# A change to a kernel

A Trainium2 kernel in raw Bass. Each change is traced through the code before it is run; then its result is given, and at the end why.

## The inputs

From the reference program:

~~~python
D_MODEL = 2048
BATCH = 1
SEQ = 512
DEPTH = 2
N_EVEN = (DEPTH + 1) // 2
N_ODD = DEPTH // 2
RMS_EPS = 1e-6
DA_HEADS = 8
DA_QK_DIM = 64
DA_V_DIM = 2 * DA_QK_DIM
DA_WIDTH = DA_HEADS * DA_V_DIM
DA_QK_WIDTH = DA_HEADS * 2 * DA_QK_DIM
DA_QBLOCK = 128
GD_HEADS = 8
GD_DK = 128
GD_DV = 128
GD_WIDTH = GD_HEADS * GD_DV
GD_QKV = 2 * GD_HEADS * GD_DK + GD_WIDTH
GD_CONV = 4
GD_CHUNK = 64
EVEN_MIX = DA_WIDTH + GD_WIDTH
EV_A_END = 2 * DA_QK_WIDTH + 2 * DA_WIDTH
EV_SPLITS = (DA_QK_WIDTH, 2 * DA_QK_WIDTH, 2 * DA_QK_WIDTH + DA_WIDTH, EV_A_END, EV_A_END + GD_QKV, EV_A_END + GD_QKV + GD_WIDTH, EV_A_END + GD_QKV + GD_WIDTH + GD_HEADS)
EVEN_IN = EV_A_END + GD_QKV + GD_WIDTH + 2 * GD_HEADS
SW_HEADS = 32
SW_KV_HEADS = 4
SW_GROUP = SW_HEADS // SW_KV_HEADS
SW_HEAD_DIM = 64
SW_WIDTH = SW_HEADS * SW_HEAD_DIM
SW_KV_WIDTH = SW_KV_HEADS * SW_HEAD_DIM
SW_WINDOW = 128
ODD_SPLITS = (SW_WIDTH, SW_WIDTH + SW_KV_WIDTH, SW_WIDTH + 2 * SW_KV_WIDTH)
def setup_inputs(seed: int = 0) -> dict:
    key = jax.random.key(seed)
    ks = jax.random.split(key, 21)
    f32 = jnp.float32
    d = D_MODEL
    def nrm(k, shape, s):
        return jax.random.normal(k, shape, f32) * s
    dt = jnp.exp(jax.random.uniform(ks[14], (N_EVEN, GD_HEADS), f32, math.log(1e-3), math.log(1e-1)))
    return {
        'x': nrm(ks[0], (BATCH, SEQ, d), 1.0),
        'c': nrm(ks[1], (BATCH, d), 1.0),
        'norm_w': 1.0 + nrm(ks[2], (DEPTH, d), 0.02),
        'ada_w': nrm(ks[3], (DEPTH, d, 3 * d), 0.5 * d ** -0.5),
        'ada_b': nrm(ks[4], (DEPTH, 3 * d), 0.02),
        'ev_w_in': nrm(ks[5], (N_EVEN, d, EVEN_IN), d ** -0.5),
        'ev_w_out': nrm(ks[6], (N_EVEN, EVEN_MIX, d), EVEN_MIX ** -0.5),
        'ev_lam_q1': nrm(ks[7], (N_EVEN, DA_QK_DIM), 0.1),
        'ev_lam_k1': nrm(ks[8], (N_EVEN, DA_QK_DIM), 0.1),
        'ev_lam_q2': nrm(ks[9], (N_EVEN, DA_QK_DIM), 0.1),
        'ev_lam_k2': nrm(ks[10], (N_EVEN, DA_QK_DIM), 0.1),
        'ev_diff_norm': 1.0 + nrm(ks[11], (N_EVEN, DA_V_DIM), 0.02),
        'ev_conv_w': nrm(ks[12], (N_EVEN, GD_CONV, GD_QKV), GD_CONV ** -0.5),
        'ev_A_log': jnp.log(jax.random.uniform(ks[13], (N_EVEN, GD_HEADS), f32, 1.0, 16.0)),
        'ev_dt_bias': dt + jnp.log(-jnp.expm1(-dt)),
        'ev_delta_norm': 1.0 + nrm(ks[15], (N_EVEN, GD_DV), 0.02),
        'od_w_in': nrm(ks[16], (N_ODD, d, ODD_IN), d ** -0.5),
        'od_w_out': nrm(ks[17], (N_ODD, SW_WIDTH, d), SW_WIDTH ** -0.5),
        'od_sinks': nrm(ks[18], (N_ODD, SW_HEADS), 0.5),
        'final_norm_w': 1.0 + nrm(ks[19], (d,), 0.02),
    }
def setup_inputs(seed=0):
    import zlib
    import numpy as np
    out = dict(_drawn_inputs(seed))
    spreads = {}
    factors = {'norm_w': 8.0,
     'ada_b': 3.316,
     'ev_lam_q1': 64.0,
     'ev_lam_k1': 64.0,
     'ev_lam_q2': 8.0,
     'ev_lam_k2': 8.0,
     'ev_diff_norm': 8.0,
     'ev_A_log': 3.03,
     'ev_delta_norm': 8.0,
     'od_sinks': 64.0,
     'final_norm_w': 8.382}
    for name, (base, spread) in spreads.items():
        noise = np.random.default_rng([zlib.crc32(name.encode()), seed]).standard_normal(out[name].shape)
        drawn = base * np.exp(spread * noise) if base else spread * noise
        out[name] = jnp.asarray(drawn.astype(out[name].dtype))
    for name, factor in factors.items():
        out[name] = (out[name] * factor).astype(out[name].dtype)
    return out
~~~

## The kernel

This version passes the check below. Parts that the changes do not touch are left out, as marked.

~~~python
from contextlib import ExitStack
import numpy as np
import concourse.bass as bass
from concourse import mybir
F32 = mybir.dt.float32
F32R = mybir.dt.float32r
ALU = mybir.AluOpType
ACT = mybir.ActivationFunctionType
AX = mybir.AxisListType.X
P = 128
D = 2048
T = 512
# ... lines 13 to 21 left out
N_EARLY = 5
# ... lines 23 to 28 left out
CONST_PARTS = [("ident", 128), ("ones", 128), ("tri", 128), ("lev", 5 * 32), ("neg", 128),
               ("id32", 32), ("quad", 2), ("dist0", 512), ("slope0", 8), ("slope1", 32), ("sel", 2), ("part", 64), ("spread", 128), ("nbias", 2)]
# ... lines 31 to 41 left out
def constants():
# ... lines 43 to 45 left out
    c["ones"] = np.ones((P, P))
# ... lines 47 to 61 left out
    c["spread"] = np.broadcast_to(p[:, None] % 32 == 0, (P, P))
# ... lines 63 to 72 left out
def build(nc, t, debug=None):
    ctx = ExitStack()
    with ctx:
        def sb(name, shape, dt=F32, where=ctx):
            return where.enter_context(nc.sbuf_tensor(name, shape, dt))
        def sem(name):
            return ctx.enter_context(nc.semaphore(name))
        mov_hi = sb("mov_hi", [P, KC * T], F32R)
        mov_lo = sb("mov_lo", [P, KC * T], F32R)
        res = sb("res", [P, KC * T])
# ... lines 83 to 86 left out
        ADA_W = 512
        ada_t = sb("ada_t", [P, 4 * ADA_W])
        ada_acc = sb("ada_acc", [P, ADA_W])
# ... lines 90 to 93 left out
        silu_c = sb("silu_c", [P, KC])
# ... lines 95 to 105 left out
        def con(name, rows=slice(0, P)):
            a, w = CONST_AT[name]
            return const[rows, a:a + w]
        ident = con("ident")
        ones = con("ones")
        ph = ExitStack()
        x_in = [sb(f"x_in{i}", [P, 4 * ADA_W], where=ph) for i in range(2)]
# ... lines 113 to 116 left out
        ada_row = sb("ada_row", [P, ADA_W], where=ph)
        ada_x = sb("ada_x", [P, 4 * ADA_W], where=ph)
        ada_q = [ada_t[:], x_in[0][:], x_in[1][:], ada_x[:]]
# ... lines 120 to 141 left out
        S = sb("S", [P, P], where=l0)
# ... lines 143 to 190 left out
        SA0, SA1, TR, OA, GO, GW = bank[2:8]
# ... lines 192 to 194 left out
        w_pack, w_early, ada_first, ada_late = t["w_pack"], t["w_early"], t["ada_first"], t["ada_late"]
        in_par = sem("in_par")
        in_const = sem("in_const")
        in_x = [sem(f"in_x{q}") for q in range(4)]
        tanh_c = sem("tanh_c")
        silu_c_ok = sem("silu_c_ok")
# ... lines 201 to 206 left out
        hn_ok = sem("hn_ok")
        hi_ok = sem("hi_ok")
        lo_ok = sem("lo_ok")
        modA_ok = sem("modA_ok")
        in_ada_p = [sem(f"in_ada_p{i}") for i in range(4)]
# ... lines 212 to 217 stand in the diff
        ada_col_out = sem("ada_col_out")
        in_ada = [sem(f"in_ada{i}") for i in range(2)]
        ada_used = sem("ada_used")
        ada_sum = sem("ada_sum")
        ada_out = sem("ada_out")
# ... lines 223 to 226 left out
        v_step = sem("v_step")
# ... lines 228 to 329 left out
        def wait(eng, s, v):
            if v > 0:
                eng.wait_ge(s, v)
# ... lines 333 to 355 left out
        lev = lambda l: con("lev")[:, 32 * l:32 * l + 32].unsqueeze(1).to_broadcast([P, 4, 32])
# ... lines 357 to 363 left out
        def silu_n(h, k):
            early = h < N_EARLY
            return N_EARLY + 5 * h - min(h, N_EARLY) + {"before": 0, "k": 1, "q": 2, "z3": 2 if early else 3, "v": 3 if early else 4,
                                                        "z7": 4 if early else 5}[k]
# ... lines 368 to 387 left out
        SC1 = ((SA0, SA1), (GW, OA))
# ... lines 389 to 399 left out
        def _(sp):
            sp.dma_start(params[:], t["params"]).then_inc(in_par, 16)
            sp.dma_start(const[:], t["consts0"]).then_inc(in_par, 16)
            sp.dma_start(res[:, 0:4 * T], t["x_t"][0]).then_inc(in_x[0], 16)
            def load_w(it, m, n0):
                if it * m + n0 < 2:
                    sp.wait_ge(wle_ok, 7 + n0)
                wait(sp, w_lo_ok, it * (4 * m) + 4 * (n0 - 1))
# ... lines 408 to 435 stand in the diff
            def head_loads(h):
                for c in range(NC0):
                    if (h, c) in AT0 and not (c == 0 and h == 0):
                        load_w(0, 0, AT0[h, c] + 1)
                    ada_pair(8 * h + c)
                    if c == 3 and h == 0:
                        sp.wait_ge(grow_ok, 1)
                        sp.dma_start(g_spill[:, :], kd[0:NH0, :]).then_inc(g_spilled, 16)
                        sp.wait_ge(g_spilled, 16)
                    if c == 5 and h < NH0 - 1:
                        sp.wait_ge(qg_ok, h + 1)
                        sp.dma_start(gB[:], g_spill[h + 1:h + 2, :].to_broadcast([P, T])).then_inc(in_g, 16)
            for h in range(NH0):
                head_loads(h)
            def out_loads(i, n0, nxt, xr_, base, last, ahead=0):
                for c in range(2):
                    wait(sp, res_ok, i * 2 + (base + c - 1))
                    n = 2 * i + c
                    sp.dma_start(xr_[c][:, 0:T], x_spill[n] if base else t["x_t"][n // 4, :, n % 4 * T:n % 4 * T + T])\
# ... lines 455 to 460 left out
            def out_stores(i):
                for c in range(2):
                    sp.wait_ge(res_ok, i * 2 + (c + 1))
                    sp.dma_start(x_spill[bass.ds(i * 2 + c, 1), :, :].rearrange("a p t -> (a p) t"),
                                 res[:, bass.ds(i * (2 * T) + c * T, T)]).then_inc(spilled, 16)
# ... lines 466 to 469 left out
            sp.wait_ge(dy_ok, NH0)
# ... lines 471 to 480 left out
            sp.dma_start(dist1[:], t["consts1"]).then_inc(in_kv, 16)
            load_w(0, 0, N_L1)
            for c in range(2):
                sp.wait_ge(kvf_ok, c + 1)
                sp.dma_start(k_spill[c * P:(c + 1) * P, :], kv_f[:]).then_inc(k_out, 16)
                sp.wait_ge(k_out, 16 * (c + 1))
            sp.wait_ge(k_out, 32)
            def group_loads(g):
                for c in range(1, 9):
                    if c == 2:
                        wait(sp, s1_ok, g * GH)
                        for r in range(2):
                            sp.dma_start(kcur[R[r], P:P + T],
# ... lines 494 to 499 left out
            sp.wait_ge(spilled, 16 * 16)
            load_w(0, 2, N_OUT1 + 1)
            load_w(0, 2, N_OUT1 + 2)
            sp.wait_ge(y1_ok, 4 * NG1)
# ... lines 504 to 507 left out
            def store(p, a, b):
                t0, t1 = PARTS[p]
                sp.dma_start(t["out"][:, KC * t0 + a * (t1 - t0):KC * t0 + b * (t1 - t0)], out_part(p, a, b)).then_inc(stored, 16)
            for p in range(2):
                for n, (a, b) in enumerate(OUT_D):
                    sp.wait_ge(fo_ok, p * (KC - N_POOL) + b - N_POOL)
                    store(p, a, b)
                    sp.wait_ge(po_ok, p * N_POOL + OUT_P[n][1])
                    store(p, *OUT_P[n])
            sp.wait_ge(stored, 2 * 16 * (len(OUT_D) + len(OUT_P)))
        @block.tensor
        def _(pe):
            mm = nc.tensor.matmul
            def proj_slot(n0, m, it, s, free=None, first=None, order=range(KC), done=None):
# ... lines 522 to 526 left out
                elif order is LATE:
                    pe.wait_ge(w_lo_ok, 4 * n0 + max(order[2 * s], order[2 * s + 1]) // 4 + 1)
                elif s % 2 == 0:
# ... lines 530 to 535 left out
                    mm(PJ[r], w_hi[r][:, ks], mov_hi[:, kt], start=(j == 0), stop=False)
                    mm(PJ[r], w_hi[r][:, ks], mov_lo[:, kt], start=False, stop=False)
                    ins = mm(PJ[r], w_lo[r][:, ks], mov_hi[:, kt], start=False, stop=(j == KC - 1))
                if s == SLOTS - 1:
                    ins.then_inc(proj, 1)
                if done is not None:
# ... lines 542 to 558 stand in the diff
                if part == 0:
                    pe.wait_ge(wle_ok, e + 1)
                if part % 2 == 0:
                    pe.wait_ge(lo_ok, k + 1)
                kt = slice(k * T, k * T + T)
                for b in range(part % 2 * 3, part % 2 * 3 + 3):
                    ks = slice((kk * NB_E + b) * P, (kk * NB_E + b) * P + P)
                    mm(EARLY[b], w_hi[e % 2][:, ks], mov_hi[:, kt], start=(k == 0), stop=False)
                    mm(EARLY[b], w_hi[e % 2][:, ks], mov_lo[:, kt], start=False, stop=False)
                    ins = mm(EARLY[b], w_lo[e % 2][:, ks], mov_hi[:, kt], start=False, stop=(k == KC - 1))
                    if k == KC - 1 or (part == 3 and b == NB_E - 1):
                        ins.then_inc(proj_e, 1)
            pe.wait_ge(in_par, 32)
            pe.wait_ge(zero_ok, 1)
# ... lines 573 to 591 stand in the diff
            def gates_turn():
                pe.wait_ge(ba_sb, 1)
                pe.wait_ge(silu_ok, 4)
                for i in range(TT):
                    ins = nc.tensor.transpose(TR[:, i * P:i * P + P], ba_f[:, i * P:i * P + P], ident)
                ins.then_inc(ba_up, 1)
            def gates_sums():
                pe.wait_ge(gates_ok, 1)
                g_all = gate_g[:].rearrange("p t h -> p (t h)")
                for j, m in enumerate((con("tri"), sums[:, 0:P], sums[:, P:2 * P], ones, sums[:, 2 * P:3 * P])):
                    mm(OA[:, 32 * j:32 * j + 32], m, g_all, start=True, stop=True)
                for i in range(TT):
                    ins = mm(TR[0:NH0, i * P:i * P + P], gate_g[:, i, :], con("tri"), start=True, stop=True)
                ins.then_inc(gsum, 1)
            def all_sums(before, h):
# ... lines 607 to 611 left out
                for q, buf in enumerate((tmpK, tmpQ, tA, pa[1])):
                    if (h, before)[q // 2] is not None:
                        ins = mm(SA0[Q[q], :], con("part")[:, 32 * (q // 2):32 * (q // 2) + 32], buf[:], start=True, stop=True,
                                 tile_position=(0, 32 * q))
                ins.then_inc(sums_ok, 1)
            def all_spread(before, h):
# ... lines 618 to 621 left out
                for q, out in enumerate((SA0, SA1, TR, GW)):
                    if (h, before)[q // 2] is not None:
                        ins = mm(out, con("spread", Q[q]), tmpK[Q[q], :], start=True, stop=True, tile_position=(32 * q, 0))
                ins.then_inc(spread_ok, 1)
            def g_rows():
                pe.wait_ge(gB_ok, 1)
                for i in range(TT):
                    ins = mm(GW[:, i * P:i * P + P], gB[:, i * P:i * P + P], con("tri"), start=True, stop=True)
# ... lines 630 to 637 left out
            def k_tokens(h):
                wait(pe, grn_ok, h)
# ... lines 640 to 648 left out
            def blocks(out_ap, lhs, rhs):
                for i in range(TT):
                    for q in range(4):
                        c = slice(32 * i, 32 * i + 32)
                        ins = mm(out_ap[Q[q], c], lhs(q, i, c), rhs(q, i, c), start=True, stop=True, tile_position=(32 * q, 32 * q))
# ... lines 654 to 656 left out
            def inverse_first(h):
                settle()
                pe.wait_ge(xt0_ok, h + 1)
                blocks(SA0[:, P:2 * P], lambda q, i, c: XX[Q[q], 1, c], lambda q, i, c: con("id32", Q[q])).then_inc(x1_ok, 1)
# ... lines 661 to 671 left out
            def last_y(h):
                settle()
                pe.wait_ge(xlast_ok, h + 1)
                for i in range(TT):
                    for q in (0, 2):
                        c = slice(32 * i, 32 * i + 32)
                        ins = mm(SA0[Q[q + 1], c], MT[Q[q], i, 32:64], XX[Q[q], 0, c], start=True, stop=True,
                                 tile_position=(32 * q, 32 * q + 32))
                ins.then_inc(y_ok, 1)
            def last_z(h):
                settle()
                pe.wait_ge(yev_ok[5], h + 1)
                for i in range(TT):
                    c = slice(32 * i, 32 * i + 32)
                    for q in (0, 2):
                        mm(SA1[Q[q], P + 32 * i:P + 32 * i + 32], Y[Q[q + 1], c], XX[Q[q + 1], 1, c], start=True, stop=True,
                           tile_position=(32 * q + 32, 32 * q))
                for i in range(TT):
                    c = slice(32 * i, 32 * i + 32)
                    ins = mm(SA1[Q[1], c], XX[Q[1], 1, c], Y[Q[1], c], start=True, stop=True, tile_position=(32, 32))
# ... lines 692 to 719 left out
            def scan_a(h, c):
                pe.wait_ge(S_ok, h * 3 + c)
                mm(GW[:, 0:P], WT[:, c, :], S[:], start=True, stop=True).then_inc(ws_ok, 1)
            def scan_b(h, c):
                cc = slice(c * P, c * P + P)
                if c == 0:
                    wait(pe, gy_ok, h)
# ... lines 727 to 733 left out
                if c < TT - 1:
                    ins = mm(GW[:, P:2 * P], kd[:, cc], new, start=True, stop=True)
# ... lines 736 to 761 left out
            def values(h):
                pe.wait_ge(ATev_ok, h * 4 + 4)
                pe.wait_ge(ada_out, h + 1)
                for b in range(TT):
                    for j in range(b + 1):
                        a = (b * (b + 1) // 2 + j) * P
                        ins = mm(OA[:, b * P:b * P + P], vtok[:, j, :], AT[:, a:a + P], start=(j == 0), stop=(j == b))
                ins.then_inc(pv_ok, 1)
            def ada_stage(b, out):
                pe.wait_ge(ada_used, 16 * (b + 1))
                wait(pe, ada_out, b)
                for j in range(4):
                    for q in range(4):
                        ins = mm(out[Q[q], j:j + 1], ada_acc[:, j * P + 32 * q:j * P + 32 * q + 32], ones[:, 0:1], start=True, stop=True,
                                 tile_position=(0, 32 * q))
                ins.then_inc(ada_sum, 1)
            def head_ada(h):
# ... lines 779 to 782 left out
                ada_stage(h, OA)
# ... lines 784 to 838 left out
            def row_sums(stage, osq_):
                pe.wait_ge(acc_ok, (KC - 2) * (stage + 1))
                mm(TR, ones, (sqa0, sqa1)[stage][:], start=True, stop=False)
                if stage == 0:
                    ada_stage(B_OUT0 + 3, OA)
                pe.wait_ge(osq_ok, KC * (stage + 1))
                mm(TR, ones, osq_[1][:], start=False, stop=True).then_inc(oss_ok, 1)
            def out_chunks(i, n0, base, first, last, osq_):
                for c in range(2):
# ... lines 848 to 853 left out
                    if n % 4 == 3 and n < KC - 1:
                        ada_stage(B_OUT0 + n // 4, OA)
# ... lines 856 to 877 left out
            def scores1(g, w):
# ... lines 879 to 882 left out
                wait(pe, t1_ok, 16 * g + 4 * w)
                wait(pe, ev1_ok, g * GH + 2 * w)
                for n in range(4):
                    for half_ in range(2):
                        q0, k0 = n * P + 64 * half_, n % 2 * 256 + 64 * half_
                        for r in range(2):
                            ins = mm(SC1[n // 2][r][R[half_], k0:k0 + 192], q1[R[r], w * T + q0:w * T + q0 + 64],
                                     kcur[R[r], q0:q0 + 192], start=True, stop=True, tile_position=(64 * r, 64 * half_))
                    if n % 2 == 1:
                        ins.then_inc(s1_ok, 1)
            def turn1(g, u):
                pe.wait_ge(r1_ok, g * GH + u + 1)
                wait(pe, ev1_ok, g * GH + u - 1)
                if u == 6:
                    pe.wait_ge(ada_out, B_L1 + g + 1)
                for n in range(4):
                    ins = nc.tensor.transpose((TR, OA)[u % 2][:, n * P:n * P + P], pr[u % 2][:, n * P:n * P + P], ident)
# ... lines 900 to 969 left out
            def part_sum(p, c):
                t0, t1 = PARTS[p]
                if c == 0:
                    pe.wait_ge(acc_ok, 2 * KC - 5)
                    mm((TR, OA)[p][:, t0:t1], ones, sqa1[:, t0:t1], start=True, stop=False)
                pe.wait_ge(sq_part, 2 * p + c + 1)
                ins = mm((TR, OA)[p][:, t0:t1], ones, osq2[c][:, t0:t1], start=False, stop=(c == 1))
# ... lines 977 to 993 left out
        def _(act):
            f = nc.scalar.activation
            step = Chain(act, a_step)
            def split_hi(n0, m, it, q):
                r = w_ring(n0)
                if q == 0:
# ... lines 1000 to 1002 left out
                    wait(act, proj, it * m + (n0 - 1))
                c = slice(q * 4 * P, q * 4 * P + 4 * P)
                f(w_hi[r][:, c], w_raw[r][:, c], ACT.Copy).then_inc(w_hi_ok, 1)
            act.wait_ge(in_par, 32)
            f(silu_c[:], cols[:, 0:KC], ACT.Tanh, scale=0.5).then_inc(tanh_c, 1)
            nc.scalar.preload_act_table_set("natural_log_exp_and_others")
            for k in range(KC):
                if k >= 3:
                    act.wait_ge(sqx_ok, k - 2)
                if k % 4 == 0:
                    act.wait_ge(in_x[k // 4], 16)
                f(sq[k % 2][:] if k > 0 else sqx[:], res[:, k * T:k * T + T], ACT.Square).then_inc(sq_ok, 1)
# ... lines 1015 to 1017 left out
            def affine(k, A, B, buf):
                act.wait_ge(hn_ok, k + 1)
                step(f(buf, buf, ACT.Identity, scale=A, bias=B))
                f(mov_hi[:, k * T:k * T + T], buf, ACT.Copy).then_inc(hi_ok, 1)
            act.wait_ge(ss_k, 1)
            rstd(rstd0[:], OA, 1.0 / D).then_inc(rstd_ok, 1)
            act.wait_ge(gsteps, 1)
            f(small[:, 8:10], small[:, 8:10], ACT.Exp)
            f(small[:, 16:24], alog, ACT.Exp).then_inc(gsteps_a, 1)
            def early_hi(e):
# ... lines 1028 to 1039 stand in the diff
                    affine(k, modA[:, k:k + 1], mod[:, k:k + 1], (hh + sq)[k % 4][:])
            for q in range(4):
                split_hi(0, 0, 0, q)
            act.wait_ge(proj_e, 8)
            f(ba_f[:], PJ[0], ACT.Copy).then_inc(ba_sb, 1)
            act.wait_ge(lo_ok, KC)
# ... lines 1046 to 1053 left out
            def gates_b():
                act.wait_ge(gsteps, 3)
                for j, dst in ((1, c_kg), (2, c_kd)):
                    f(dst[:].rearrange("p t h -> p (t h)"), OA[:, 32 * j:32 * j + 32], ACT.Exp)
                f(egl[:].rearrange("p t h -> p (t h)"), OA[:, 96:128], ACT.Exp).then_inc(gsteps_a, 1)
            def to_raw(h, i):
# ... lines 1060 to 1063 left out
                f(raw[:, 3:3 + T], PJ[w_ring(n0)], ACT.Copy).then_inc(raw_in, 1)
# ... lines 1065 to 1077 left out
            def aqk_out(h, i):
                n0 = AT0[h, 4 + i]
                act.wait_ge(proj, n0 + 1)
                f((aq, ak)[i][:], PJ[w_ring(n0)], ACT.Copy, scale=(0.125, 1.0)[i]).then_inc(aqk_ok, 1)
            def decays(h):
                act.wait_ge(dT_ok, h + 1)
                f(pa[0][:], pa[0][:], ACT.Exp).then_inc(dec_ok, 1)
                for i in range(TT):
                    rows = (GW if h == 0 else gB)[:, i * P:i * P + P]
                    ins = f(gB[:, i * P:i * P + P], rows, ACT.Exp, bias=first_sum[:, i, h:h + 1])
                ins.then_inc(egc_ok, 1)
            def v_copy(h):
                act.wait_ge(vtr_ok, h + 1)
                f(cv[:], TR, ACT.Copy).then_inc(vt_ok, 1)
            def y_copy(h, l):
                act.wait_ge(y_ok, h * 5 + l)
                if l < 5:
                    f(Y, SA0[:, 0:P], ACT.Copy).then_inc(yev_ok[l], 1)
                else:
                    f(Y[Q[1], :], SA0[Q[1], 0:P], ACT.Copy)
                    f(Y[Q[3], :], SA0[Q[3], 0:P], ACT.Copy).then_inc(yev_ok[l], 1)
            def across_copy(h):
                act.wait_ge(off_ok[0], h + 1)
                f(YA[R[1], :], SA0[R[1], 0:256], ACT.Copy).then_inc(off_ok[1], 1)
            def w_copy(h):
                act.wait_ge(W_ok, h + 1)
                f(WT[:], tile4(SA1), ACT.Copy).then_inc(wt_ok, 1)
            def vtok_copy(h):
                act.wait_ge(avt_ok, h + 1)
                f(vtok[:], tile4(TR), ACT.Copy).then_inc(vtok_ok, 1)
# ... lines 1108 to 1114 left out
            def turn_copy(h, b):
                act.wait_ge(at_ok, h * 4 + b + 1)
                a = b * (b + 1) // 2 * P
                f(AT[:, a:a + (b + 1) * P], TR[:, 0:(b + 1) * P], ACT.Copy).then_inc(ATev_ok, 1)
# ... lines 1119 to 1121 left out
            def att_square(h):
                act.wait_ge(pv_ok, h + 1)
                f(pa[1][:], OA, ACT.Square).then_inc(dsq_ok, 1)
            def all_rstd(before, h):
# ... lines 1126 to 1130 left out
                f(tmpK[rows, :], tmpK[rows, :], ACT.Exp, scale=-0.5, bias=con("nbias", rows)[:, 1:2]).then_inc(rn_ok, 1)
            def spread_copies(before, idx):
                act.wait_ge(spread_ok, idx + 1)
                f(pa[1][:], GW, ACT.Copy).then_inc(drn_ok, 1)
                f(tA[:], TR, ACT.Copy).then_inc(grn_ok, 1)
# ... lines 1136 to 1156 left out
            def split_y(j):
                k = LATE[j]
                act.wait_ge(gy_ok if k >= NH0 else dy_ok, k % NH0 + 1)
                f(mov_hi[:, k * T:k * T + T], res[:, k * T:k * T + T], ACT.Copy).then_inc(hi_ok, 1)
# ... lines 1161 to 1205 left out
            def out_chunks(i, n0, base, osq_, last_n=False, after=None, split=False):
                for c in range(2):
                    for q in range(4):
                        if split and c == 0:
                            split_hi(n0 + 2, 2, i, q)
                        elif not (last_n and c == 1) and not split:
# ... lines 1212 to 1216 left out
                    f(osq_[c][:] if n > 0 else (sqa0, sqa1)[base // KC][:], res[:, n * T:n * T + T], ACT.Square).then_inc(osq_ok, 1)
# ... lines 1218 to 1231 left out
            for c in range(4):
# ... lines 1233 to 1239 left out
                f(kv_f[:], PJ[w_ring(N_KV + c)], ACT.Copy).then_inc(kvf_ok, 1)
# ... lines 1241 to 1246 left out
            def q1_copy(g, w):
                n0 = N_L1 + 2 * w
                act.wait_ge(proj, g * 8 + (n0 + 1))
                f(q1[:, w * T:w * T + T], PJ[w_ring(n0)], ACT.Copy, scale=0.125).then_inc(q1_ok, 1)
# ... lines 1251 to 1262 left out
            def group(g, before=None):
                st = merged(group_stages(g), group_stages(before) if before is not None else {})
                for s in range(8 * SLOTS):
# ... lines 1266 to 1275 left out
                    elif s % 2 == 0:
# ... lines 1277 to 1280 left out
            def split_y1(ks):
                for k in ks:
                    act.wait_ge(y1_ok, k + 1)
                    f(mov_hi[:, k * T:k * T + T], res[:, k * T:k * T + T], ACT.Copy).then_inc(hi_ok, 1)
# ... lines 1285 to 1291 left out
            def final_scale(i, c):
                n = 2 * i + c
                if n < N_POOL:
                    act.wait_ge(osq_ok, KC + n + 1)
                    f(res[:, n * T:n * T + T], res[:, n * T:n * T + T], ACT.Copy,
# ... lines 1297 to 1303 left out
            for p, (t0, t1) in enumerate(PARTS):
                for c in range(2):
# ... lines 1306 to 1309 left out
                    f(osq2[c][:, t0:t1], res[:, k * T + t0:k * T + t1], ACT.Square).then_inc(sq_part, 1)
                act.wait_ge(oss_ok, p + 2)
                step(f(rs2[0][:, t0:t1], (TR, OA)[p][:, t0:t1], ACT.Ln, scale=1.0 / D, bias=EPS))
# ... lines 1313 to 1315 left out
        def _(dve):
# ... lines 1317 to 1324 left out
            V.memset(ada_row[:], 0.0).then_inc(zero_ok, 1)
            dve.wait_ge(in_par, 32)
            dve.wait_ge(tanh_c, 1)
            step(V.scalar_tensor_tensor(out=silu_c[:], in0=silu_c[:], scalar=1.0, in1=cols[:, 0:KC],
                                        op0=ALU.add, op1=ALU.mult))
            V.tensor_scalar(silu_c[:], silu_c[:], 0.5, None, ALU.mult).then_inc(silu_c_ok, 1)
            def ada_tile(kk):
                w, c = ada_t[:, kk % 4 * ADA_W:(kk % 4 + 1) * ADA_W], silu_c[:, kk:kk + 1]
                if kk == 0:
                    ins = V.tensor_scalar(ada_acc[:], w, c, None, ALU.mult)
                else:
                    ins = V.scalar_tensor_tensor(out=ada_acc[:], in0=w, scalar=c, in1=ada_acc[:], op0=ALU.mult, op1=ALU.add)
                ins.then_inc(ada_used, 1)
            def ada_next(b, kk):
                dve.wait_ge(in_ada[kk // 2 % 2], 64 * b + 16 * (kk // 4 + 1))
                if kk > 0:
                    dve.wait_ge(ada_used, 16 * b + kk)
                else:
                    wait(dve, ada_sum, b)
                ada_tile(kk)
            def ada_finish(b, out):
                dve.wait_ge(ada_sum, b + 1)
                c = slice(ADA_AT[b], ADA_AT[b] + 4)
                V.tensor_tensor(mod[:, c], out[:, 0:4], ada_b[:, c], ALU.add).then_inc(ada_out, 1)
            def norm0(k):
                if k >= 4:
                    dve.wait_ge(lo_ok, k - 3)
                V.tensor_tensor((hh + sq)[k % 4][:], res[:, k * T:k * T + T], rstd0[:], ALU.mult).then_inc(hn_ok, 1)
# ... lines 1353 to 1356 left out
            def norm1(k):
                if k >= 4:
                    dve.wait_ge(lo_ok, 2 * KC + k - 3)
                V.scalar_tensor_tensor(out=(h1 + osq)[k % 4][:], in0=res[:, k * T:k * T + T], scalar=modA[:, KC + k:KC + k + 1],
                                       in1=rstd1[:], op0=ALU.mult, op1=ALU.mult).then_inc(hn_ok, 1)
            def split_lo1(k):
# ... lines 1363 to 1368 stand in the diff
                    dve.wait_ge(sqx_ok, k - 1)
                V.tensor_tensor(sqx[:], sqx[:], sq[k % 2][:], ALU.add).then_inc(sqx_ok, 1)
            dve.wait_ge(in_const, 32)
            lv = lamv[:].rearrange("p (a b c) -> p a b c", a=2, b=2)
            step(V.tensor_tensor(lamp[:].rearrange("p (a c) -> p a c", a=2), lv[:, :, 0, :], lv[:, :, 1, :], ALU.mult))
            V.tensor_reduce(small[:, 8:10], lamp[:].rearrange("p (a c) -> p a c", a=2), AX, ALU.add).then_inc(gsteps, 1)
# ... lines 1375 to 1378 left out
            def early_lo(e):
                dve.wait_ge(whe_ok, e + 1)
                V.tensor_tensor(w_lo[e % 2][:, 0:EW], w_raw[e % 2][:, 0:EW], w_hi[e % 2][:, 0:EW].bitcast(F32), ALU.subtract)\
                    .then_inc(wle_ok, 1)
            def lam_steps():
                dve.wait_ge(gsteps_a, 1)
                step(V.tensor_tensor(sm(LAM), sm(8), sm(9), ALU.subtract))
                step(V.tensor_scalar(sm(LAM), sm(LAM), LAM_INIT, None, ALU.add))
# ... lines 1387 to 1393 left out
                step(V.tensor_copy(sm(NBIAS), con("nbias")[:, 0:1]))
                step(V.tensor_copy(small[Q[3], NBIAS:NBIAS + 1], small[Q[3], LEPS:LEPS + 1]))
            sm = lambda c: small[:, c:c + 1]
            dve.wait_ge(rstd_ok, 1)
            for e in range(8):
# ... lines 1399 to 1404 stand in the diff
                dve.wait_ge(ada_col_out, e + 1)
# ... lines 1406 to 1412 stand in the diff
                    lam_steps()
            for q in range(4):
                split_lo(0, 0, 0, q)
            for h, (buf, bank_) in enumerate(zip(hh + sq + [sqx], (PJ[1], SA0, SA1, TR, GO))):
                dve.wait_ge(tanh_ok, h + 1)
                V.scalar_tensor_tensor(out=res[:, (NH0 + h) * T:(NH0 + h) * T + T], in0=buf[:], scalar=1.0, in1=bank_,
                                       op0=ALU.add, op1=ALU.mult).then_inc(silu_ok, 1)
            step(V.memset(raw[:, 0:3], 0.0))
            def gates_a():
# ... lines 1422 to 1425 left out
                step(V.tensor_tensor(a, a, heads(dtb), ALU.add))
# ... lines 1427 to 1429 left out
            def gates_b():
                dve.wait_ge(gsteps_a, 2)
                dve.wait_ge(gsteps, 2)
                step(V.tensor_scalar(beta[:], g_tmp[0][:], 0.5, 0.5, ALU.mult, ALU.add))
                step(V.tensor_tensor(gate_g[:], g_tmp[1][:], g_tmp[3][:], ALU.add))
                step(V.tensor_tensor(gate_g[:], gate_g[:], small[:, 16:24].unsqueeze(1).to_broadcast([P, 4, 8]), ALU.mult))
                V.tensor_scalar(gate_g[:], gate_g[:], -1.0, None, ALU.mult).then_inc(gates_ok, 1)
            def gates_c():
                dve.wait_ge(gsum, 1)
                flat = lambda ap: ap[:].rearrange("p t h -> p (t h)")
                V.tensor_copy(flat(gc), OA[:, 0:32])
                V.tensor_copy(kd[0:NH0, :], TR[0:NH0, :]).then_inc(grow_ok, 1)
                V.tensor_copy(flat(first_sum), OA[:, 128:160]).then_inc(gsteps, 1)
# ... lines 1443 to 1448 left out
            def split_y(j):
                k = LATE[j]
                dve.wait_ge(hi_ok, KC + j + 1)
                V.tensor_tensor(mov_lo[:, k * T:k * T + T], res[:, k * T:k * T + T],
                                mov_hi[:, k * T:k * T + T].bitcast(F32), ALU.subtract).then_inc(lo_ok, 1)
            def conv(h, i, taps=range(4)):
# ... lines 1455 to 1458 left out
                for j in taps:
# ... lines 1460 to 1462 left out
                    else:
                        ins = V.scalar_tensor_tensor(out=dst[:], in0=raw[:, j:j + T], scalar=tap, in1=dst[:],
                                                     op0=ALU.mult, op1=ALU.add)
# ... lines 1466 to 1469 left out
            def conv_silu(h, i):
                dst, u = (ck, cq, cv)[i], (tmpK, tmpQ, tmpK)[i]
                dve.wait_ge(tanh_ok, silu_n(h, "kqv"[i]))
                V.scalar_tensor_tensor(out=dst[:], in0=u[:], scalar=1.0, in1=dst[:], op0=ALU.add, op1=ALU.mult)\
                    .then_inc(silu_ok, 1)
            def z_silu(h, c):
                dve.wait_ge(tanh_ok, silu_n(h, ("z3", "z7")[c // 4]))
                off = (NH0 if c == 3 else 0) * T
                V.scalar_tensor_tensor(out=res[:, bass.ds(h * T + off, T)], in0=cq[:], scalar=1.0, in1=PJ[w_ring(AT0[h, c])],
                                       op0=ALU.add, op1=ALU.mult).then_inc(silu_ok, 1)
# ... lines 1480 to 1485 left out
            def decay_exponents(h):
# ... lines 1487 to 1491 left out
                step(V.tensor_tensor(dec, tile4(GW if h == 0 else gB[:]), head_col(gc, h).to_broadcast([P, 4, P]), ALU.subtract))
                V.tensor_tensor(dec, dec, con("neg").unsqueeze(1).to_broadcast([P, 4, P]), ALU.add).then_inc(dT_ok, 1)
# ... lines 1494 to 1498 left out
            def kk_decay(h):
                dve.wait_ge(kk_ok, h + 1)
                dve.wait_ge(dec_ok, h + 1)
                wait(dve, pv_ok, h)
# ... lines 1503 to 1507 left out
                step(V.tensor_scalar(MD, MT[:, :, 32:64], con("quad")[:, 1:2], None, ALU.mult))
                V.scalar_tensor_tensor(out=MD, in0=MT[:, :, 0:32], scalar=con("quad")[:, 0:1], in1=MD,
                                       op0=ALU.mult, op1=ALU.add).then_inc(kk_out, 1)
# ... lines 1511 to 1523 left out
            def inverse_start(h):
                dve.wait_ge(kk_out, 2 * h + 2)
                step(V.tensor_tensor(CT, MD, lev(0), ALU.mult))
                V.tensor_tensor(tile4(XT_), CT, con("id32").unsqueeze(1).to_broadcast([P, 4, 32]), ALU.add)\
# ... lines 1528 to 1560 left out
            def new_values(h, c):
                dve.wait_ge(ws_ok, h * 3 + c)
                V.scalar_tensor_tensor(out=vnew[:], in0=GW[:, 0:P], scalar=nbeta[:, c, h:h + 1],
                                       in1=bU[:, c * P:c * P + P], op0=ALU.mult, op1=ALU.add).then_inc(vn_ok, 1)
            def new_state(h, c):
                dve.wait_ge(so_ok, h * 4 + c + 1)
                if c == 0:
                    V.tensor_copy(S[:], GW[:, P:2 * P]).then_inc(S_ok, 1)
                    return
                V.scalar_tensor_tensor(out=S[:], in0=S[:], scalar=egl[:, c, h:h + 1],
                                       in1=GW[:, P:2 * P], op0=ALU.mult, op1=ALU.add).then_inc(S_ok, 1)
            def gated(h, out_bank, buf, w, off, ready, done):
                dve.wait_ge(ready, h + 1)
                step(V.scalar_tensor_tensor(out=buf[:], in0=out_bank, scalar=sm(w), in1=buf[:], op0=ALU.mult, op1=ALU.mult))
                y = res[:, bass.ds(h * T + off * T, T)]
                V.tensor_tensor(y, y, buf[:], ALU.mult).then_inc(done, 1)
            def biased(h, b):
                E = P * (b + 1)
                pb, s_ = plane(h, b)
                for m, src in ((0, SA0), (1, SA1)):
# ... lines 1581 to 1583 left out
                    V.scalar_tensor_tensor(out=pb[m][:, 0:E], in0=con("dist0")[:, T - E:T],
                                           scalar=con("slope0")[:, bass.ds(h, 1)], in1=src[:, 0:E],
# ... lines 1586 to 1589 left out
            def combine(h, b):
# ... lines 1591 to 1596 left out
                V.scalar_tensor_tensor(out=pb[0][:, 0:E], in0=pb[1][:, 0:E], scalar=s_[:, 7:8], in1=pb[0][:, 0:E],
                                       op0=ALU.mult, op1=ALU.add).then_inc(da_a, 1)
            def tail_stages(h):
# ... lines 1600 to 1610 left out
                st.setdefault(29, []).append(lambda: gated(h, OA, pa[1], WSUB, 0, drn_ok, dy_ok))
# ... lines 1612 to 1629 left out
            def head(h, before=None):
# ... lines 1631 to 1652 left out
                ada_finish(h, OA)
# ... lines 1654 to 1671 left out
            def add_square(n, base, osq_):
# ... lines 1673 to 1677 left out
                V.tensor_tensor(acc[:], acc[:], osq_[n % 2][:], ALU.add).then_inc(acc_ok, 1)
            def out_chunks(i, n0, base, xr_, xbase, gate, osq_, last_n=False, after=None, split=False):
                for c in range(2):
# ... lines 1681 to 1686 left out
                    if base == 0:
                        if n % 4 == 0 and n > 0:
                            ada_finish(B_OUT0 + n // 4 - 1, OA)
# ... lines 1690 to 1693 left out
                    V.scalar_tensor_tensor(out=res[:, bass.ds(i * (2 * T) + c * T, T)], in0=PJ[w_ring(n0 + c)],
                                           scalar=mod[:, bass.ds(i * 2 + (gate + c), 1)], in1=xr_[c][:, 0:T],
                                           op0=ALU.mult, op1=ALU.add).then_inc(res_ok, 1)
# ... lines 1697 to 1728 left out
            def z1_silu(g, c):
                dve.wait_ge(th1_ok, g * 4 + c + 1)
                V.scalar_tensor_tensor(out=res[:, bass.ds(g * (4 * T) + c * T, T)], in0=u1[:], scalar=1.0,
                                       in1=PJ[w_ring(N_L1 + 2 * c + 1)], op0=ALU.add, op1=ALU.mult).then_inc(z1_ok, 1)
            blk = lambda ap: ap.rearrange("p (n c) -> p n c", n=4)
            def biased1(g, w, hf):
# ... lines 1735 to 1741 left out
                if hf == 0:
                    wait(dve, tr1_ok, GH * g + 2 * w)
# ... lines 1744 to 1837 left out
            for p, (t0, t1) in enumerate(PARTS):
                for c in range(2):
# ... lines 1840 to 1842 left out
                    V.scalar_tensor_tensor(out=res[:, k * T + t0:k * T + t1], in0=PJ[w_ring(N_OUT1 + k)][:, t0:t1],
                                           scalar=mod[:, 80 + k:80 + k + 1], in1=xr2[c][:, t0:t1],
                                           op0=ALU.mult, op1=ALU.add).then_inc(res_part, 1)
# ... lines 1846 to 1901 left out
~~~

## The check

Each version is built for the chip and then run in the instruction-level simulator with its race detector on. The run must end, and the outputs must be finite and agree with the reference within bounds. A version can fail by a data race, a semaphore race, a deadlock, NaN or inf, wrong values, a read of memory that it has not written, or a refusal by the build. The simulator fills memory that was never written with NaN and refuses most reads of bytes that still belong to an earlier tile.

## Change 1, to the kernel above

~~~diff
--- before.py
+++ after.py
@@ -212,6 +212,7 @@
         whe_ok = sem("whe_ok")
         wle_ok = sem("wle_ok")
         proj_e = sem("proj_e")
+        ade_used = sem("ade_used")
         ada_p_used = sem("ada_p_used")
         ada_row_ok = sem("ada_row_ok")
         ada_col = sem("ada_col")
@@ -408,28 +409,34 @@
                 sp.dma_start(w_raw[w_ring(n0)][:], w_pack[bass.ds(it * m + n0, 1), :, :].rearrange("a p c -> (a p) c"))\
                     .then_inc(in_w[w_ring(n0)], 16)
             def first_ada(e, q):
-                u = 4 * e + q
-                wait(sp, ada_p_used, u - 3)
-                sp.dma_start(ada_q[u % 4], ada_first[u]).then_inc(in_ada_p[u % 4], 16)
+                if q == 0:
+                    wait(sp, ade_used, e)
+                elif e > 0:
+                    sp.wait_ge(ada_p_used, 3 * (e - 1) + q)
+                sp.dma_start(ada_q[q], ada_first[4 * e + q]).then_inc(in_ada_p[q], 16)
             def early_w(e):
                 wait(sp, wle_ok, e - 1)
                 sp.dma_start(w_raw[e % 2][:, 0:EW], w_early[e]).then_inc(in_w[e % 2], 16)
-            for q in range(4):
-                first_ada(0, q)
-                if q < 3:
-                    sp.dma_start(res[:, (q + 1) * 4 * T:(q + 2) * 4 * T], t["x_t"][q + 1]).then_inc(in_x[q + 1], 16)
-                if q == 0:
+            first_ada(0, 0)
+            for q in range(1, 4):
+                sp.dma_start(res[:, q * 4 * T:(q + 1) * 4 * T], t["x_t"][q]).then_inc(in_x[q], 16)
+                if q == 1:
                     sp.dma_start(lamv[:], t["lam"]).then_inc(in_const, 16)
                     sp.dma_start(sums[:], t["consts2"]).then_inc(in_const, 16)
+                first_ada(0, q)
             early_w(0)
+            first_ada(1, 0)
             for e in range(1, 8):
-                for q in range(4):
-                    first_ada(e, q)
-                    if q == 0:
-                        early_w(e)
+                early_w(e)
+                first_ada(e, 1)
+                if e < 7:
+                    first_ada(e + 1, 0)
+                first_ada(e, 2)
+                first_ada(e, 3)
             load_w(0, 0, 0)
             load_w(0, 0, 1)
-            sp.wait_ge(ada_p_used, 32)
+            sp.wait_ge(ada_p_used, 24)
+            sp.wait_ge(ade_used, 8)
             def ada_pair(n):
                 wait(sp, ada_used, 2 * n - 2)
                 sp.dma_start(ada_t[:, n % 2 * 2 * ADA_W:(n % 2 + 1) * 2 * ADA_W], ada_late[n]).then_inc(in_ada[n % 2], 16)
@@ -542,17 +549,16 @@
                     ins.then_inc(done, 1)
             EARLY = [PJ[0], PJ[1], SA0, SA1, TR, GO]
             def ada_products(e, q):
-                u = 4 * e + q
-                pe.wait_ge(in_ada_p[u % 4], 16 * (u // 4 + 1))
+                pe.wait_ge(in_ada_p[q], 16 * (e + 1))
                 for j in range(4):
                     kk = 4 * q + j
-                    ins = mm(GW[32 * j:32 * j + 1, :], silu_c[:, kk:kk + 1], ada_q[u % 4][:, j * ADA_W:(j + 1) * ADA_W],
-                             start=(q == 0), stop=(q == 3), tile_position=(0, 32 * j))
+                    ins = mm(GW[32 * j:32 * j + 1, :], silu_c[:, kk:kk + 1], ada_q[q][:, j * ADA_W:(j + 1) * ADA_W],
+                             start=(q == 1), stop=(q == 3), tile_position=(0, 32 * j))
                 ins.then_inc(ada_p_used, 1)
             def ada_columns(e):
                 pe.wait_ge(ada_row_ok, e + 1)
                 for j in range(4):
-                    ins = mm(OA[:, 4 * e + j:4 * e + j + 1], ada_row[:, j * P:j * P + P], con("spread")[:, 0:1], start=True, stop=True)
+                    ins = mm(OA[:, 4 * e + j:4 * e + j + 1], (ada_acc, ada_row)[e % 2][:, j * P:j * P + P], ones[:, 0:1], start=True, stop=True)
                 ins.then_inc(ada_col, 1)
             def early(e, part):
                 kk, k = part // 2, 2 * e + part // 2
@@ -573,19 +579,22 @@
             mm(GW, ada_row[:, 0:P], ada_row[:], start=True, stop=True)
             pe.wait_ge(silu_c_ok, 1)
             for e in range(8):
-                if e == 1:
+                ada_products(e, 1)
+                ada_products(e, 2)
+                if e >= 2:
+                    early(e - 2, 3)
+                if e >= 1:
+                    early(e - 1, 0)
+                ada_products(e, 3)
+                if e >= 1:
+                    early(e - 1, 1)
+                else:
                     pe.wait_ge(sqx_ok, KC - 1)
                     mm(OA, ones, sqx[:], start=True, stop=True).then_inc(ss_k, 1)
                     pe.wait_ge(rstd_ok, 1)
-                if e > 0:
-                    ada_columns(e - 1)
-                for q in range(4):
-                    ada_products(e, q)
-                    if q == 0 and e >= 2:
-                        early(e - 2, 3)
-                    elif q > 0 and e >= 1:
-                        early(e - 1, q - 1)
-            ada_columns(7)
+                ada_columns(e)
+                if e >= 1:
+                    early(e - 1, 2)
             early(6, 3)
             for part in range(4):
                 early(7, part)
@@ -1028,12 +1037,7 @@
                 act.wait_ge(in_w[e % 2], 16 * (e // 2 + 1))
                 wait(act, proj_e, e - 1)
                 f(w_hi[e % 2][:, 0:EW], w_raw[e % 2][:, 0:EW], ACT.Copy).then_inc(whe_ok, 1)
-            def early_row(e):
-                act.wait_ge(ada_p_used, 4 * (e + 1))
-                wait(act, ada_col, e)
-                f(ada_row[:], GW, ACT.Copy).then_inc(ada_row_ok, 1)
             for e in range(8):
-                early_row(e)
                 early_hi(e)
                 act.wait_ge(modA_ok, e + 1)
                 for k in (2 * e, 2 * e + 1):
@@ -1363,6 +1367,22 @@
                 dve.wait_ge(hi_ok, 2 * KC + k + 1)
                 V.scalar_tensor_tensor(out=mov_lo[:, k * T:k * T + T], in0=(h1 + osq)[k % 4][:], scalar=mod[:, 48 + k:48 + k + 1],
                                        in1=mov_hi[:, k * T:k * T + T].bitcast(F32), op0=ALU.add, op1=ALU.subtract).then_inc(lo_ok, 1)
+            ada_acc_of = lambda e: (ada_acc, ada_row)[e % 2][:]
+            def early_ada(e):
+                dve.wait_ge(silu_c_ok, 1)
+                wait(dve, ada_col, e - 1)
+                dve.wait_ge(in_ada_p[0], 16 * (e + 1))
+                for j in range(4):
+                    w, c = ada_q[0][:, j * ADA_W:(j + 1) * ADA_W], silu_c[:, j:j + 1]
+                    if j == 0:
+                        step(V.tensor_scalar(ada_acc_of(e), w, c, None, ALU.mult))
+                    else:
+                        ins = V.scalar_tensor_tensor(out=ada_acc_of(e), in0=w, scalar=c, in1=ada_acc_of(e), op0=ALU.mult, op1=ALU.add)
+                        if j < 3:
+                            step(ins)
+                        else:
+                            ins.then_inc(ade_used, 1)
+            early_ada(0)
             for k in range(1, KC):
                 dve.wait_ge(sq_ok, k + 1)
                 if k >= 2:
@@ -1399,6 +1419,12 @@
                 k2 = slice(2 * e, 2 * e + 2)
                 norm0(2 * e)
                 norm0(2 * e + 1)
+                if e < 7:
+                    early_ada(e + 1)
+                early_lo(e)
+                dve.wait_ge(ada_p_used, 3 * (e + 1))
+                dve.wait_ge(ade_used, e + 1)
+                V.tensor_tensor(ada_acc_of(e), GW, ada_acc_of(e), ALU.add).then_inc(ada_row_ok, 1)
                 dve.wait_ge(ada_col, e + 1)
                 V.tensor_tensor(halves(mod[:, 0:2 * KC])[:, :, k2], OA[:, 4 * e:4 * e + 4].rearrange("p (c k) -> p c k", c=2),
                                 halves(ada_b[:, 0:2 * KC])[:, :, k2], ALU.add).then_inc(ada_col_out, 1)
@@ -1406,7 +1432,6 @@
                 V.scalar_tensor_tensor(out=modA[:, k2], in0=mod[:, KC + 2 * e:KC + 2 * e + 2], scalar=1.0,
                                        in1=cols[:, C_NORM + 2 * e:C_NORM + 2 * e + 2],
                                        op0=ALU.add, op1=ALU.mult).then_inc(modA_ok, 1)
-                early_lo(e)
                 split_lo0(2 * e)
                 split_lo0(2 * e + 1)
                 if e == 1:
~~~

### Trace

1. Hunks in order.
 - Semaphores: adds `ade_used`.
 - SP: `first_ada` gates slot q=0 on `ade_used` and slots 1 to 3 on `ada_p_used`; buffer index becomes q. The loop with the x loads, `lamv` and `sums` is rewritten, in the same order. The loop interleaves `early_w(e)`, `first_ada(e,1)`, `first_ada(e+1,0)`. Final waits become 24 and 8.
 - PE `ada_products`: q 1 to 3 only, start at q==1, bank GW. `ada_columns` reads `ada_acc`/`ada_row` by parity against `ones`, into OA.
 - PE loop: new order, with `ada_columns(e)` inside trip e.
 - ACT: `early_row` removed.
 - DVE: `early_ada` added, writing `ada_acc`/`ada_row` from `ada_t`. `early_lo(e)` moves up, and a GW add raises `ada_row_ok`.

2. Coverage of the sum. For each e, DVE takes kk = 0..3 (`silu_c[:, j:j + 1]`, `ada_q[0]`); PE takes kk = 4q+j, 4..15. The slot q of `ada_first[4 * e + q]` matches both. All 16 row blocks appear once. The DVE part is spread over 128 partitions, and the PE part sits in rows 0, 32, 64, 96 of GW; a column sum with `ones` adds both.

3. Does replacing `spread` by `ones` pick up rubbish from GW's other rows? `mm(GW, ada_row[:, 0:P], ada_row[:], start=True, stop=True)` writes exact zeros to all 128 rows, after `zero_ok`. Later products have one output row per quadrant. The Trainium skill's PSUM page says that a `first_mm` clears bits, not data, and that unwritten partitions keep their data. The zeros therefore stay, through all eight trips.

4. Accumulation group: start at q=1, continued by q=2 and 3; the four j lie in separate quadrants of GW. Between them PE runs `early`, whose banks PJ[0], PJ[1], SA0, SA1, TR, GO exclude GW and OA. No start clears an open GW group.

5. GW across trips. DVE reads it after `ada_p_used` reaches 3(e+1): 3, 6, ..., 24. PE's next write is `ada_products(e+1,1)`, issued after `ada_columns(e)`, which waits `ada_row_ok >= e + 1`, raised by that DVE add. Neither a bank collision nor an overwrite arises. The add takes one PSUM input and one SBUF input, writes fp32 to SBUF, and is legal for that engine.

6. OA across trips. `mm(OA, ones, sqx[:], ...)` is followed by `pe.wait_ge(rstd_ok, 1)`, raised after ACT's read, before `ada_columns(0)`. DVE reads OA columns 4e..4e+3 after `ada_col >= e+1`, then waits `ada_col_out >= e+1` itself. Only in the next trip does it raise `ada_row_ok` to e+2, which admits the next OA write. The removed ACT detour through `modA_ok` is not needed for this order.

7. Accumulator buffers. Trip e uses `ada_acc` when even, `ada_row` when odd. `early_ada(e)` waits `ada_col >= e-1`, which means that `ada_columns(e-2)` has finished reading the same buffer. e=2 waits 1; e=7 waits 6.
 e=0 and e=1 have no such wait. Could `early_ada(1)` overwrite `ada_row` while the zeroing matmul reads it? It runs after `dve.wait_ge(rstd_ok, 1)`, and `rstd_ok` follows `ss_k` from a later PE matmul. The skill's tensor-engine page gives matmuls program-order completion, so the zero read is over. The memset of `ada_row` is also ordered through `zero_ok`.

8. Same-engine dependences on DVE. The ScalarE/VectorE read-after-write hazard needs a wait or an explicit drain. Instructions j=0,1,2 pass through `step`; j=3 raises `ade_used`, and the add comes after `dve.wait_ge(ade_used, e + 1)`. Could `early_ada(e+1)`, run earlier, satisfy this wait for the wrong increment? The increments come in order, so value e+1 is already trip e's. `silu_c` is covered by `dve.wait_ge(silu_c_ok, 1)`.

9. DMA slots. Slot 0, load e, waits `ade_used >= e`, so `early_ada(e-1)` has read it. Slot q, load e, waits `3 * (e - 1) + q`: e=1,q=1 gives 1, the first product; e=7,q=3 gives 21, `ada_products(6,3)`. Each `in_ada_p[q]` has one load in flight, and consumers wait 16(e+1). `ada_pair` overwrites `ada_t` after `ade_used` 8 and `ada_p_used` 24 = 8·3. Nothing is short.

10. Deadlock, first trips. SP reaches `first_ada(1,0)`, needing `ade_used` 1. `early_ada(0)` needs only `in_ada_p[0]` 16 and `silu_c_ok`, so it proceeds and the square loop follows. PE does `ada_products(0,1..3)`, all loaded, then the sqx sum; `rstd_ok` releases DVE. In trip 0 `early_ada(1)` needs `in_ada_p[0]` 32, already issued. SP stops at `first_ada(2,0)` until `ade_used` 2, which this supplies.

11. Middle trip, e=4. DVE's `early_ada(5)` needs `first_ada(5,0)`, behind `early_w(4)` (`wle_ok` 3, trip 2), `first_ada(4,1)` (`ada_p_used` 10, `ada_products(3,1)`) and `ade_used` 5 (trip 3). `early_lo(4)` needs ACT's `early_hi(4)`, which needs `proj_e` 3, from `early(2,3)`. PE does this in trip 4 after `ada_products(4,1)` and `(4,2)`, whose loads need counts 10 and 11. Then `early(3,0)` needs `wle_ok` 4 and `lo_ok` 7, both DVE trip 3. `ada_products(4,3)` gives 15, releasing the DVE add. Each wait points to earlier work, so no cycle forms.

12. Last trip. DVE skips `early_ada(8)` by `if e < 7`. PE does `early(5,3)`, `early(6,0..2)`, then `early(6,3)` and `early(7,0..3)`: every part appears once, in order, so `proj_e` keeps its counts.

13. Removed `early_row` waits: `ada_p_used` and `ada_col`. They protected GW and `ada_row`, which ACT no longer touches in this early loop. `early_hi` keeps `in_w` and `proj_e`; `affine` keeps `modA_ok` and `hn_ok`. Moving `early_lo(e)` before the add leaves its `whe_ok` gate, which carries PE's release of `w_lo` through `proj_e`.

14. Tail reuse. `ada_acc` is last read by `ada_columns(6)`; DVE awaits `ada_col` 7 and 8 before any late tile writes it. `ada_row`'s last reader is still `ada_columns(7)`. What later occupies the `ph` space is left out; the printed final PE reads of that space are no later relative to `ada_columns(7)` than formerly.

15. The rewritten x loop keeps `in_x[1..3]` and both `in_const` increments. They precede anything gated, so no consumer starves.

16. Weighing: no fault was found on the printed lines. The riskiest new access is `early_ada(1)` writing `ada_row` with no `ada_col` wait, closed by `dve.wait_ge(rstd_ok, 1)`; next is the all-row GW sum, closed by the zeroing matmul. The forecast is a pass.

Verdict before the run: it passes the check (chance of passing: 88 in 100).

### Result

The version passed the check. It also gave the right result on a Trainium2 chip.

## Why change 1 passed

A near version failed with a data race:

~~~text
RaceCondition: Single-core race (core 0)
READ(silu_c) without proper synchronization with prior op WRITE(silu_c) which is DVE instruction #3, but this READ is only synchronized with DVE instructions through #2.
Prior Instruction I-14558 : DVE TensorScalarPtr wait:S[v_step]>=1 out=[dt.float32@silu_c_set:[[16, 128], [1, 16]]] in=[dt.float32@silu_c_set:[[16, 128], [1, 16]], 0.5] op0=AluOpType.mult reverse0=False op1=AluOpType.bypass reverse1=False apply_transpose=False is_tensor_scalar_addr=False is_scalar_tensor_tensor=False is_tensor_tensor_scan=False negate_second_output=False  update:S[silu_c_ok]++1
[cut]
~~~

From that version to this one:

~~~diff
--- before.py
+++ after.py
@@ -1370,4 +1370,6 @@
             ada_acc_of = lambda e: (ada_acc, ada_row)[e % 2][:]
             def early_ada(e):
+                dve.wait_ge(silu_c_ok, 1)
+                wait(dve, ada_col, e - 1)
                 dve.wait_ge(in_ada_p[0], 16 * (e + 1))
                 for j in range(4):
@@ -1422,4 +1424,5 @@
                 early_lo(e)
                 dve.wait_ge(ada_p_used, 3 * (e + 1))
+                dve.wait_ge(ade_used, e + 1)
                 V.tensor_tensor(ada_acc_of(e), GW, ada_acc_of(e), ALU.add).then_inc(ada_row_ok, 1)
                 dve.wait_ge(ada_col, e + 1)
~~~

The place most easily broken is the new DVE reader `early_ada`. It reads `silu_c` shortly after DVE itself wrote it with `V.tensor_scalar(silu_c[:], silu_c[:], 0.5, None, ALU.mult).then_inc(silu_c_ok, 1)`. Being on one engine does not make that safe: the Trainium skill's VectorE page says that the DRAIN does not make a same-engine read-after-write safe and that a semaphore removes the hazard. Here `dve.wait_ge(silu_c_ok, 1)` at the head of `early_ada` orders the read.

The near version lacks that line. Its message names the pair's write: the TensorScalarPtr that updates `silu_c_ok`, DVE instruction #3, while the read of `silu_c` is synchronized only through #2. The printed part of the message does not name the reader; it is likely the first `tensor_scalar` of `early_ada(0)`, whose scalar is `silu_c[:, j:j + 1]`.

Of the other two added lines, only the `ade_used` wait has the same character; the `ada_col` wait concerns PE's reads before DVE's writes. `dve.wait_ge(ade_used, e + 1)` orders the GW add after the j=3 accumulate, again DVE after DVE. `wait(dve, ada_col, e - 1)` states that PE has finished reading the accumulator of trip e-2; DVE has already waited for that value at `dve.wait_ge(ada_col, e + 1)` in that trip. What either omission alone would do is not run.

The trace in hindsight. The forecast was right. Step 8 decided it: it names the same-engine read-after-write and closes it with `silu_c_ok` and `ade_used`, both of which the near version lacked, the first being the one whose absence its message reports. Step 16 ranks `early_ada(1)` on `ada_row` as riskiest; that one closes at `rstd_ok`, but the near run failed at `silu_c`.

Step 7 credits the `ada_col` wait with protection that the wait in trip e-2 already gives, which is harmless. Recounted: slot waits 1 and 21, final counts 24 and 8, `ada_p_used` 10, 11 and 15, `wle_ok` 4 and `lo_ok` 7 agree with the code. 

Step 8 rests on the unprinted body of `step`, steps 6 and 7 on the unprinted `rstd` read, and step 14 on the unprinted reuse of `ph` space; the pass agrees with all three.

To carry over. When work moves onto VectorE, check each new read of bytes that VectorE itself wrote earlier, scalar operands included, for a wait or an explicit drain that covers that write, because program order on that engine does not order it.
